# A change to a kernel

A Trainium2 kernel in Tile. Each change is traced through the code before it is run; then its result is given, and at the end why.

## The inputs

From the reference program:

~~~python
D_MODEL = 1024
BATCH = 1
SEQ = 256
DEPTH = 1
HEAD_DIM = 64
SCALE = HEAD_DIM ** -0.5
NEG_INF = -1e30
EPS = 1e-6
A_GROUPS = ((128, 1), (512, 4), (2048, 16))
A_HEADS_PER_GROUP = 4
A_HEADS = A_HEADS_PER_GROUP * len(A_GROUPS)
A_WIDTH = A_HEADS * HEAD_DIM
A_OUT = A_HEADS_PER_GROUP * HEAD_DIM
A_BLOCK = max(w // d for w, d in A_GROUPS)
LRU_WIDTH = D_MODEL // 2
LRU_BLOCKS = 8
LRU_BLOCK_DIM = LRU_WIDTH // LRU_BLOCKS
CONV_WIDTH = 4
LRU_C = 8.0
C_HEADS = 8
C_WIDTH = C_HEADS * HEAD_DIM
MOBA_BLOCK = 256
MOBA_TOPK = 3
MOBA_Q_CHUNK = 32
REL_BUCKETS = 32
REL_MAX_DIST = 2048
REL_HEADS = A_HEADS + C_HEADS
FFN_HIDDEN = -(-8 * D_MODEL // (3 * 256)) * 256
IN_SIZES = (A_WIDTH, A_WIDTH, A_WIDTH, LRU_WIDTH, LRU_WIDTH, C_WIDTH, C_WIDTH, C_WIDTH, 3 * D_MODEL)
IN_COLS = sum(IN_SIZES)
DEPTH_2 = 2
ROPE_THETA = 10000.0
Q_BLOCK = 128
A_HEADS_2 = 8
A_KV_HEADS = 2
A_WINDOW = 128
B_HEADS = 4
IDX_HEADS = 4
IDX_DIM = 64
IDX_TOPK_MAX = 256
C_HEADS_2 = 4
C_NOPE = 64
def setup_inputs(seed=0):
    out = dict(first_inputs(seed))
    for name, value in second_inputs(seed + 1).items():
        if name != "x":
            out[name + "_2"] = value
    return out
def setup_inputs(seed=0):
    import zlib
    import numpy as np
    out = dict(_drawn_inputs(seed))
    spreads = {}
    factors = {'lru_ba': 8.0,
     'lru_bx': 6.514,
     'attn_sinks_2': 5.63,
     'c_q_norm_g_2': 4.216,
     'c_kv_norm_g_2': 8.0}
    for name, (base, spread) in spreads.items():
        noise = np.random.default_rng([zlib.crc32(name.encode()), seed]).standard_normal(out[name].shape)
        drawn = base * np.exp(spread * noise) if base else spread * noise
        out[name] = jnp.asarray(drawn.astype(out[name].dtype))
    for name, factor in factors.items():
        out[name] = (out[name] * factor).astype(out[name].dtype)
    return out
~~~

## The kernel

This version passes the check below. Parts that the changes do not touch are left out, as marked.

~~~python
import math
from contextlib import ExitStack
import numpy as np
import concourse.bass as bass
import concourse.tile as tile
from concourse import mybir
F32 = mybir.dt.float32
F32R = mybir.dt.float32r
BF16 = mybir.dt.bfloat16
I32 = mybir.dt.int32
AF = mybir.ActivationFunctionType
ALU = mybir.AluOpType
AX = mybir.AxisListType
P = 128
S = 256
NT = 2
D = 1024
KT = 8
HD = 64
UNIT = 2048
# ... lines 21 to 27 left out
SLOTS = 64
C_COS, C_SIN, C_COSR, C_SINR, C_MC, C_MA, C_TRI, C_IOTA, C_G, C_T4, C_SEL, C_END = np.cumsum(
    [0, 128, 128, 64, 64, 256, 128, 128, SLOTS, 4, 16, 16]).tolist()
class Weights:
    def __init__(self, nc, dram, pool, slots):
        self.nc, self.dram = nc, dram
        self.plan, self.raws, self.ready, self.used, self.kept, self.off = [], [], [], [], [], 0
        self.free = {"raw": [], "hi": [], "lo": []}
# ... lines 36 to 41 stand in the diff
    def _slot(self, kind, phase):
        for own in (phase, None):
            for s in self.free[kind]:
                if s[2] == own:
                    return s
        return None
    def _tile(self, kind, dt, slot):
        self.free[kind].remove(slot)
        return slot[0].tile([P, UNIT], dt, tag=slot[1], name=kind, bufs=1)
    def _load(self):
        slot = self._slot("raw", self.plan[0][0])
# ... lines 53 to 56 left out
        raw = self._tile("raw", F32, slot)
# ... lines 58 to 63 left out
        phase, a, b, raw, rslot, off = self.raws[0]
# ... lines 65 to 69 left out
        hi, lo = self._tile("hi", F32R, sl[0]), self._tile("lo", F32R, sl[1])
# ... lines 71 to 87 left out
    def take(self, n=1, keep=False):
        for sl in self.used:
            self.free["hi"].append(sl[0])
            self.free["lo"].append(sl[1])
        self.used = []
        self.fill()
        u = [self.ready.pop(0) for _ in range(n)]
        if keep:
            self.kept += [r[2] for r in u]
        else:
            self.used = [r[2] for r in u]
        return [r[:2] for r in u]
    def release(self):
        self.used, self.kept = self.used + self.kept, []
class Net:
    def __init__(self, tc, ctx, ins):
        self.tc, self.nc, self.ins = tc, tc.nc, ins
        nc = self.nc
        self.V, self.A = nc.vector, nc.scalar
        self.cp, self.sp, self.xp = self.pool(ctx, "cp"), self.pool(ctx, "sp"), self.pool(ctx, "xp")
# ... lines 108 to 110 left out
        self.wt = Weights(nc, ins["W"], wp, {"raw": 3, "hi": 3, "lo": 3})
        self.ident = self.cp.tile([P, P], F32, name="ident")
        self.cst = self.cp.tile([P, C_END], F32, name="cst")
    def pool(self, ctx, name, bufs=1):
        return ctx.enter_context(self.tc.tile_pool(name=name, bufs=bufs, reuse_waits="tile"))
    def state(self, tag):
        return self.xp.tile([P, D], F32, tag=tag, name=tag, bufs=NT)
    def small(self, name, n, dt=F32, bufs=6):
        return self.sp.tile([P, n], dt, tag=f"{name}", name=name, bufs=bufs)
    def bank(self, kind):
        return self.pp.tile([P, 512], F32, tag=kind, name=f"ps_{kind}", bufs={"a": 3, "o": 1, "d": 4}[kind])
    def mm(self, o, lhsT, rhs, start, stop):
        self.nc.tensor.matmul(o, lhsT, rhs, start=start, stop=stop, skip_group_check=True)
    def mm3(self, o, xh, xl, wh, wl, start, stop):
        self.mm(o, xh, wh, start, False)
        self.mm(o, xh, wl, False, False)
        self.mm(o, xl, wh, False, stop)
    def split(self, h, l, src, scale=None):
        if scale is None:
            self.A.activation(h, src, AF.Copy)
            self.V.tensor_tensor(out=l, in0=src, in1=h.bitcast(F32), op=ALU.subtract)
        else:
            self.A.activation(h, src, AF.Copy, scale=scale)
            self.V.scalar_tensor_tensor(out=l, in0=src, scalar=scale, in1=h.bitcast(F32), op0=ALU.mult,
                                        op1=ALU.subtract)
    def rsqrt(self, v, n=1):
        V = self.V
        y, t = self.small("ry", n), self.small("rt", n)
        h = self.small("rh", n, I32)
        V.tensor_scalar(out=h, in0=v.bitcast(I32), scalar1=1, scalar2=None, op0=ALU.logical_shift_right)
        V.tensor_scalar(out=y.bitcast(I32), in0=h, scalar1=-1.0, scalar2=float(RSQRT_SEED), op0=ALU.mult, op1=ALU.add)
        for _ in range(3):
            if n == 1:
                V.scalar_tensor_tensor(out=t, in0=y, scalar=y, in1=v, op0=ALU.mult, op1=ALU.mult)
            else:
                V.tensor_tensor(out=t, in0=y, in1=y, op=ALU.mult)
                V.tensor_tensor(out=t, in0=t, in1=v, op=ALU.mult)
            V.tensor_scalar(out=t, in0=t, scalar1=-0.5, scalar2=1.5, op0=ALU.mult, op1=ALU.add)
            V.tensor_tensor(out=y, in0=y, in1=t, op=ALU.mult)
        return y
    def transposes(self, srcs):
        ps = self.bank("a")
        for i, s in enumerate(srcs):
            self.nc.tensor.transpose(ps[:s.shape[1], i * P:(i + 1) * P], s, self.ident)
        return ps
    def split_T(self, x, hl, t, ks=(0, 1), scale=None):
# ... lines 157 to 160 left out
        V = self.V
# ... lines 162 to 166 left out
        V.tensor_scalar(out=v[:, 0:1], in0=s[:, 0:1], scalar1=1.0 / D, scalar2=1e-6, op0=ALU.mult, op1=ALU.add)
        V.scalar_tensor_tensor(out=v[:, 1:2], in0=s[:, 1:2], scalar=1.0 / D, in1=v[:, 0:1], op0=ALU.mult, op1=ALU.add)
# ... lines 169 to 174 left out
def tsl(t):
    return slice(t * P, (t + 1) * P)
def flat(t):
    return t.rearrange("p a b -> p (a b)")
def body(tc, ins, out):
    with ExitStack() as ctx:
        N = Net(tc, ctx, ins)
        x = [N.state("x") for _ in range(NT)]
        for t in range(NT):
            for n in range(2):
                ns = slice(n * 512, n * 512 + 512)
                N.nc.sync.dma_start(x[t][:, ns], ins["x"][tsl(t), ns])
        N.nc.scalar.dma_start(N.ident, ins["ident"])
# ... lines 188 to 193 stand in the diff
def plan(wt):
    for w in (512,) * 6 + (256,):
        wt.want("z", (4, w), (4, w))
    wt.want("z", *[(4, 512)] * 4, (4, 512), (4, 512))
    wt.want("z", *[(4, 512)] * 6)
    wt.want("z", *[(4, 512)] * 4, (2, 1024))
# ... lines 200 to 213 left out
    tc, nc, V, A, ins, wt, mm = N.tc, N.nc, N.V, N.A, N.ins, N.wt, N.mm
# ... lines 215 to 217 left out
        tp = N.pool(ctx, "tp1", 2)
        def a4(name, dt=F32):
            return ap.tile([P, 1024], dt, tag="a4", name=name)
        def a44(name, dt=F32):
            return a4(name, dt).rearrange("p (a b) -> p a b", a=4)
        g = a4("gmix")
        nc.scalar.dma_start(g, ins["g_mix"].partition_broadcast(P))
        small = bp.tile([P, 32], F32, name="small")
# ... lines 226 to 232 left out
        xT = ([a44("xTh", F32R) for _ in range(2)], [a44("xTl", F32R) for _ in range(2)])
        for t in range(NT):
            N.rms_T(x[t], a4("sq"), g, a4("hn"), xT, t)
        xh, xl = xT
# ... lines 237 to 252 left out
        cc, cn, y, q, q2 = (bp.tile([P, 4], F32, name=f"sp{i}") for i in range(5))
        V.tensor_scalar(out=q, in0=lam, scalar1=-1.0, scalar2=None, op0=ALU.mult)
        V.tensor_tensor(out=y, in0=lam, in1=q, op=ALU.max)
        V.tensor_scalar(out=cn, in0=q, scalar1=0.0, scalar2=None, op0=ALU.max)
        A.activation(y, y, AF.Exp, scale=-1.0)
        V.tensor_scalar(out=q, in0=y, scalar1=2.0, scalar2=None, op0=ALU.add)
        V.reciprocal(q, q)
        V.tensor_tensor(out=q, in0=q, in1=y, op=ALU.mult)
        V.tensor_tensor(out=q2, in0=q, in1=q, op=ALU.mult)
        V.tensor_scalar(out=y, in0=q2, scalar1=1.0 / 19.0, scalar2=1.0 / 17.0, op0=ALU.mult, op1=ALU.add)
# ... lines 263 to 265 left out
        V.tensor_tensor(out=y, in0=y, in1=q, op=ALU.mult)
        V.scalar_tensor_tensor(out=y, in0=y, scalar=2.0, in1=cn, op0=ALU.mult, op1=ALU.add)
        V.tensor_scalar(out=cc, in0=y, scalar1=-LAM_C, scalar2=None, op0=ALU.mult)
        V.tensor_scalar(out=cn, in0=y, scalar1=LAM_C, scalar2=None, op0=ALU.mult)
# ... lines 270 to 291 left out
        pss = formB(512)
        for i in range(2):
            A.activation(xpad[:, 2 * i:2 * i + 2, 3:259], pss[i].rearrange("p (a b) -> p a b", a=2), AF.Copy)
        pss = formB(512)
# ... lines 296 to 299 left out
        dst = [(qa, i) for i in range(6)] + [(ka, i) for i in range(6)]
# ... lines 301 to 330 left out
        V.tensor_tensor(out=ig, in0=ig, in1=flat(xc), op=ALU.mult)
# ... lines 332 to 337 left out
        V.scalar_tensor_tensor(out=r_, in0=r_, scalar=1.0, in1=th, op0=ALU.add, op1=ALU.mult)
        A.activation(r_, r_, AF.Sqrt)
        V.tensor_tensor(out=ig, in0=ig, in1=r_, op=ALU.mult)
# ... lines 341 to 343 left out
        V.tensor_tensor(out=th, in0=th, in1=ge, op=ALU.mult)
# ... lines 345 to 348 left out
            PT = tp.tile([P, n, 384], F32, tag="PT", name="PT", bufs=2, padded_shape=[P, 3, 384])
            for t in range(NT):
                nk = P * (t + 1)
                lg = tp.tile([P, n, 256], F32, tag="lg", name="lg", bufs=2, padded_shape=[P, 3, 256])
# ... lines 353 to 381 left out
        mix = [N.state("m") for _ in range(NT)]
# ... lines 383 to 428 left out
        qc, kc = a4("qc"), a4("kc")
# ... lines 430 to 433 left out
        pss = formA(512)
# ... lines 435 to 438 left out
        for hp in range(4):
# ... lines 440 to 448 left out
        (wh, wl), = wt.take()
# ... lines 450 to 458 left out
def ffn_block1(N, x, mix):
    nc, V, A, ins, wt = N.nc, N.V, N.A, N.ins, N.wt
    with ExitStack() as ctx:
        ap = N.pool(ctx, "ap2", 11)
        hp = N.pool(ctx, "hp2", 2)
        ep = N.pool(ctx, "ep2")
        wt.add(ep, "f", {"raw": 1, "hi": 2, "lo": 2})
        def a4(name, dt=F32):
            return ap.tile([P, 1024], dt, tag="a4", name=name)
# ... lines 468 to 489 left out
        acc = [[N.bank("d") for _ in range(2)] for _ in range(NT)]
# ... lines 491 to 499 left out
            hf = hp.tile([P, 2, 256], F32, tag="hf", name="hf", bufs=2)
            h = [hp.tile([P, 2, 256], F32R, tag=n, name=n, bufs=3) for n in ("hh", "hl")]
# ... lines 502 to 533 left out
        for d in downs:
            down(*d)
        wt.release()
        for t in range(NT):
            for n in range(2):
                ns = slice(n * 512, n * 512 + 512)
# ... lines 540 to 546 stand in the diff
    V.memset(N.ones, 1.0)
    N.wr = cp.tile([P, KT, 32], F32, name="wr")
    nc.gpsimd.dma_start(N.wr, ins["wr"])
    N.rbias = cp.tile([P, 16], F32, name="rbias")
    nc.gpsimd.dma_start(N.rbias, ins["rbias"].partition_broadcast(P))
    N.ma = cp.tile([P, 256], F32, name="ma")
# ... lines 553 to 566 stand in the diff
            return a4(name, dt).rearrange("p (a b) -> p a b", a=4)
        def k2(name, dt=F32):
            return tp.tile([P, 512], dt, tag="k2", name=name, bufs=4)
        sink = tp.tile([P, 8], F32, name="sink", bufs=1)
        nc.gpsimd.dma_start(sink, ins["sinks"][l].partition_broadcast(P))
        nsink = tp.tile([P, 8], F32, name="nsink", bufs=1)
        V.tensor_scalar(out=nsink, in0=sink, scalar1=-1.0, scalar2=None, op0=ALU.mult)
        cg = tp.tile([P, 384], F32, name="cg", bufs=1)
        nc.gpsimd.dma_start(cg, ins["cg"][l].partition_broadcast(P))
# ... lines 576 to 582 stand in the diff
            pss = [N.bank("d") for _ in range(NT)]
            w = wt.take(2)
            for t in range(NT):
                for k in range(KT):
                    wh, wl = w[k // 4]
                    N.mm3(pss[t][:, :width], xT[0][k // 4][:, k % 4, tsl(t)], xT[1][k // 4][:, k % 4, tsl(t)],
                          wh[:, k % 4, :], wl[:, k % 4, :], k == 0, k == KT - 1)
            return pss
# ... lines 591 to 607 left out
        def four_T(r, dst, t):
            ps = N.transposes([r[:, i * P:(i + 1) * P] for i in range(4)])
            nc.any.tensor_copy(dst[:, :, tsl(t)], ps.rearrange("p (a b) -> p a b", a=4))
        def heads(r, n):
            return r.rearrange("p (h d) -> p h d", d=HD)[:, 0:n, :]
        def doubled(r):
            return r[:, 256:512].rearrange("p (k r d) -> p k r d", k=2, r=2)
        vv = tp.tile([P, NT, 448], F32, name="vv", bufs=1)
        iw = tp.tile([P, NT, 4], F32, name="iw", bufs=1)
        kc = a4("kc").rearrange("p (t c) -> p t c", t=2)
        F0, F2, F3, QC, KC = (a44(n) for n in ("F0", "F2", "F3", "QC", "KC"))
        pss = proj(484)
        for t in range(NT):
            ps = pss[t]
            A.activation(vv[:, t, 128:192], ps[:, 384:448], AF.Copy)
            A.activation(iw[:, t, :], ps[:, 448:452], AF.Copy, scale=1.0 / 16.0)
            r = k2("r")
            rope(ps[:, 0:384], t, 6, HD, C_COS, C_SIN, [(heads(r, 4), 0, 4, 1), (doubled(r), 4, 6, 2)])
# ... lines 626 to 633 stand in the diff
                r0 = (h % 2) * HD
                ps = N.bank("a")
                mm(ps[:, :nk], F0[r0:r0 + HD, h // 2, tsl(t)], F0[r0:r0 + HD, 2, :nk], True, True)
                rl = k2("rl")
                A.activation(rl[:, :nk], ps[:, :nk], AF.Relu)
                if h == 0:
                    V.tensor_scalar(out=acc[:, :nk], in0=rl[:, :nk], scalar1=iw[:, t, 0:1], scalar2=None, op0=ALU.mult)
                else:
                    V.scalar_tensor_tensor(out=acc[:, :nk], in0=rl[:, :nk], scalar=iw[:, t, h:h + 1], in1=acc[:, :nk],
                                           op0=ALU.mult, op1=ALU.add)
            V.tensor_tensor(out=acc[:, :nk], in0=acc[:, :nk], in1=mc[:, 256 - nk:], op=ALU.add)
            for _ in range(8):
                m8 = N.small("m8", 8)
                V.max(out=m8, in_=acc[:, :nk])
# ... lines 648 to 772 stand in the diff
        ns = slice(n * 512, n * 512 + 512)
        N.V.scalar_tensor_tensor(out=z[:, ns], in0=x[:, ns], scalar=ALPHA, in1=ps[n], op0=ALU.mult, op1=ALU.add,
                                 accum_out=s[:, n:n + 1])
    return s
def layer_norm(N, z, s, ln, sq, done=None):
    V, A = N.V, N.A
    m, v = N.small("zm", 1), N.small("rv", 2)
    V.tensor_scalar(out=m, in0=s[:, 0:1], scalar1=s[:, 1:2], scalar2=-1.0 / D, op0=ALU.add, op1=ALU.mult)
    A.activation(sq, z, AF.Square, bias=m, accum_out=v[:, 0:1])
    V.tensor_scalar(out=v[:, 1:2], in0=v[:, 0:1], scalar1=1.0 / D, scalar2=1e-5, op0=ALU.mult, op1=ALU.add)
    r = N.rsqrt(v[:, 1:2])
    for n in range(2):
        ns = slice(n * 512, n * 512 + 512)
        V.scalar_tensor_tensor(out=z[:, ns], in0=z[:, ns], scalar=m, in1=ln[0][:, ns], op0=ALU.add, op1=ALU.mult)
        V.scalar_tensor_tensor(out=z[:, ns], in0=z[:, ns], scalar=r, in1=ln[1][:, ns], op0=ALU.mult, op1=ALU.add)
        if done is not None:
# ... lines 789 to 899 stand in the diff
                               for g in range(4)])
            rs = slice(t * SLOTS, (t + 1) * SLOTS)
            nc.any.tensor_copy(flat(PT)[rs, :], ps[rs, :])
        base = wt.offset_next()
        y = []
        pend = []
        def down(e, h, w, ya):
            for j in range(2):
                for n in range(2):
                    ns = slice(n * 512, n * 512 + 512)
# ... lines 910 to 916 stand in the diff
                y.append(hl)
        for e in range(16):
            g = e // 4
            if e % 4 == 0:
                ya = [N.bank("d") for _ in range(2)]
            pu = N.bank("a")
            for u in range(2):
# ... lines 924 to 937 stand in the diff
            pm, pt = [], []
# ... lines 939 to 945 stand in the diff
                rs = slice(t * SLOTS, (t + 1) * SLOTS)
                V.tensor_copy(p_[rs, P:2 * P], ps[rs, :P])
                pm.append(p_[:, SLOTS:P])
                pt.append(p_[rs, P:2 * P])
            ps = N.bank("a")
            for t in range(NT):
# ... lines 952 to 960 left out
            ya = [N.bank("d") for _ in range(2)]
            for i in range(4):
                o = base + (g * 4 + i) * 3 * UNIT
                pu = N.bank("a")
                for q in range(4):
                    w = a4("ow")
# ... lines 967 to 983 stand in the diff
                V.tensor_copy(yo[:, n * 512:n * 512 + 512], ya[n])
            for t in range(NT):
                for n in range(2):
                    ns = slice(n * 512, n * 512 + 512)
                    ps = N.bank("d")
                    mm(ps, pt[t], yo[t * SLOTS:(t + 1) * SLOTS, ns], True, True)
                    V.tensor_tensor(out=z[t][:, ns], in0=z[t][:, ns], in1=ps, op=ALU.add)
        z = [N.state("x") for _ in range(NT)]
        sums = []
# ... lines 993 to 1064 left out
    qa, ka, va, xb, gb, qc, kc, vc, gates = np.split(z, np.cumsum([768, 768, 768, 512, 512, 512, 512, 512])[:8].tolist(), 1)
# ... lines 1066 to 1087 left out
        kv = ukv[l].reshape(128, 4, 128)
# ... lines 1089 to 1096 left out
    wr = np.zeros((P, KT, 32), np.float32)
# ... lines 1098 to 1115 left out
    heads = [g * 4 + j for j in range(4) for g in range(3)] + list(range(12, 20))
    kind = np.zeros((4, 20), np.float32)
# ... lines 1118 to 1129 left out
    arrays, ins = {}, {}
# ... lines 1131 to 1133 left out
        ins[name] = nc.dram_tensor(f"in_{name}_dram", a.shape, mybir.dt.from_np(a.dtype), kind="ExternalInput").ap()
# ... lines 1135 to 1139 left out
~~~

## The check

Each version is built for the chip and then run in the instruction-level simulator with its race detector on. The run must end, and the outputs must be finite and agree with the reference within bounds. A version can fail by a data race, a semaphore race, a deadlock, NaN or inf, wrong values, a read of memory that it has not written, or a refusal by the build. The simulator fills memory that was never written with NaN and refuses most reads of bytes that still belong to an earlier tile. Tile gives a tile its slot at its first write; tiles of one tag take their slots in the order in which the code first writes them, while other ready work may be reordered; a deadlock over slots is found when the kernel is built.

## Change 1, to the kernel above

~~~diff
--- before.py
+++ after.py
@@ -36,6 +36,8 @@
         self.add(pool, None, slots)
     def want(self, phase, *shapes):
         self.plan += [(phase, a, b) for a, b in shapes]
+    def own(self, kind, slot):
+        self.free[kind].append(slot)
     def add(self, pool, phase, slots):
         for kind, n in slots.items():
             self.free[kind] += [(pool, f"{kind}{i}_{phase}", phase) for i in range(n)]
@@ -188,6 +190,7 @@
         plan(N.wt)
         mix = mix_block1(N, x)
         ffn_block1(N, x, mix)
+        N.rp = N.pool(ctx, "rp")
         block2_consts(N)
         for l in range(2):
             x = block2(N, x, l, out if l == 1 else None)
@@ -540,7 +543,7 @@
                 V.tensor_tensor(out=x[t][:, ns], in0=acc[t][n], in1=x[t][:, ns], op=ALU.add)
             N.rms_T(x[t], mix[t], gl, x[t], None, t)
 def block2_consts(N):
-    nc, V, ins, cp, cst = N.nc, N.V, N.ins, N.cp, N.cst
+    nc, V, ins, cp, cst = N.nc, N.V, N.ins, N.rp, N.cst
     N.tri = cp.tile([P, P], BF16, name="tri")
     V.tensor_copy(N.tri, cst[:, C_TRI:C_TRI + P])
     N.ones = cp.tile([P, P], BF16, name="ones")
@@ -553,14 +556,15 @@
     V.tensor_copy(N.ma[:, 0:P], cst[:, C_MA:C_MA + P])
     V.tensor_copy(N.ma[:, P:256], cst[:, C_MC + P:C_MC + 256])
 def block2(N, x, l, out):
-    x1 = mixer(N, x, l)
-    return experts(N, x1, l, out)
+    x1, info = mixer(N, x, l)
+    return experts(N, x1, info, l, out)
 def mixer(N, x, l):
     nc, V, A, ins, wt, cst, mm = N.nc, N.V, N.A, N.ins, N.wt, N.cst, N.mm
     mc = cst[:, C_MC:C_MC + 256]
     with ExitStack() as ctx:
-        ap = N.pool(ctx, "ap3", 15)
+        ap = N.pool(ctx, "ap3", 11)
         tp = N.pool(ctx, "tp3", 2)
+        ep = N.pool(ctx, "ep3")
         def a4(name, dt=F32):
             return ap.tile([P, 1024], dt, tag="a4", name=name)
         def a44(name, dt=F32):
@@ -576,7 +580,8 @@
         ln = [tp.tile([P, D], F32, name=f"ln{i}", bufs=1) for i in range(2)]
         for i in range(2):
             nc.gpsimd.dma_start(ln[i], ins["ln"][l, i].partition_broadcast(P))
-        xT = tuple([a44("xT", F32R) for _ in range(2)] for _ in range(2))
+        xT = [ep.tile([P, UNIT], F32R, tag=n, name=n).rearrange("p (k a b) -> p k a b", k=2, a=4) for n in ("xh", "xl")]
+        xT = [[v[:, k] for k in range(2)] for v in xT]
         for t in range(NT):
             N.split_T(x[t], xT, t)
         def proj(width):
@@ -626,8 +631,53 @@
             kv = kc[:, t, 0:384].rearrange("p (h d) -> p h d", d=96)
             rope(ps[:, 452:484], t, 1, 32, C_COSR, C_SINR, [(kv[:, None, :, 64:96], 0, 1, 4)])
             four_T(r, F0, t)
-        bmask = []
-        for t in range(NT):
+        pss = proj(512)
+        c3 = tuple(a4(n, F32R).rearrange("p (a b) -> p a b", a=4)[:, 0:3, :] for n in ("ch", "cl"))
+        for t in range(NT):
+            ps = pss[t]
+            A.activation(vv[:, t, 0:128], ps[:, 384:512], AF.Copy)
+            cn = k2("cn")
+            s, v = N.small("ss", 2), N.small("rv", 2)
+            A.activation(cn[:, 0:256], ps[:, 0:256], AF.Square, scale=256.0 ** -0.5, accum_out=s[:, 0:1])
+            A.activation(cn[:, 256:384], ps[:, 256:384], AF.Square, accum_out=s[:, 1:2])
+            V.tensor_scalar(out=v[:, 0:1], in0=s[:, 0:1], scalar1=1e-6, scalar2=None, op0=ALU.add)
+            V.tensor_scalar(out=v[:, 1:2], in0=s[:, 1:2], scalar1=1.0 / 128.0, scalar2=1e-6, op0=ALU.mult, op1=ALU.add)
+            r = N.rsqrt(v, 2)
+            for i, (c0, c1) in enumerate(((0, 256), (256, 384))):
+                V.scalar_tensor_tensor(out=cn[:, c0:c1], in0=ps[:, c0:c1], scalar=r[:, i:i + 1], in1=cg[:, c0:c1],
+                                       op0=ALU.mult, op1=ALU.mult)
+            pt = N.transposes([cn[:, i * P:(i + 1) * P] for i in range(3)])
+            N.split(c3[0][:, :, tsl(t)], c3[1][:, :, tsl(t)], pt[:, :384].rearrange("p (a b) -> p a b", a=3))
+        wq, wk = wt.take(2)
+        for t in range(NT):
+            pq, pk = N.bank("a"), N.bank("a")
+            for k in range(2):
+                N.mm3(pq[:, :384], c3[0][:, k, tsl(t)], c3[1][:, k, tsl(t)], wq[0][:, k, :], wq[1][:, k, :], k == 0,
+                      k == 1)
+            N.mm3(pk, c3[0][:, 2, tsl(t)], c3[1][:, 2, tsl(t)], wk[0][:, 0, :], wk[1][:, 0, :], True, True)
+            qt = k2("qt")
+            qv = qt[:, 0:384].rearrange("p (h d) -> p h d", d=96)
+            A.activation(qv[:, :, 0:64], pq[:, 0:256].rearrange("p (h d) -> p h d", d=64), AF.Copy)
+            rope(pq[:, 256:384], t, 4, 32, C_COSR, C_SINR, [(qv[:, :, 64:96], 0, 4, 1)])
+            kv = kc[:, t, 0:384].rearrange("p (h d) -> p h d", d=96)
+            A.activation(kv[:, :, 0:64], pk[:, 0:256].rearrange("p (h d) -> p h d", d=64), AF.Copy)
+            V.tensor_copy(vv[:, t, 192:448], pk[:, 256:512])
+            for s, dst in ((qt, QC), (kc[:, t, :], KC)):
+                pt = N.transposes([s[:, h * 96:(h + 1) * 96] for h in range(4)])
+                nc.any.tensor_copy(dst[0:96, :, tsl(t)], pt[0:96, :].rearrange("p (a b) -> p a b", a=4))
+        pss = proj(512)
+        for t in range(NT):
+            r = k2("r")
+            rope(pss[t], t, 8, HD, C_COS, C_SIN, [(heads(r, 8), 0, 8, 1)])
+            four_T(r, F2, t)
+        pss = proj(384)
+        for t in range(NT):
+            r = k2("r")
+            rope(pss[t][:, :384], t, 6, HD, C_COS, C_SIN, [(heads(r, 4), 0, 4, 1), (doubled(r), 4, 6, 2)])
+            four_T(r, F3, t)
+        for kind, tag in (("hi", "xh"), ("lo", "xl")):
+            wt.own(kind, (ep, tag, f"a{l}"))
+        def indexer(t):
             nk = P * (t + 1)
             acc = tp.tile([P, 256], F32, tag="isc", name="isc")
             for h in range(4):
@@ -648,125 +698,158 @@
                 V.match_replace(out=acc[:, :nk], in_to_replace=m8, in_values=acc[:, :nk], imm_value=-3e38)
             V.tensor_scalar(out=acc[:, :nk], in0=acc[:, :nk], scalar1=-2e38, scalar2=NEG, op0=ALU.is_gt, op1=ALU.mult)
             V.tensor_tensor(out=acc[:, :nk], in0=acc[:, :nk], in1=mc[:, 256 - nk:], op=ALU.add)
-            bmask.append(acc[:, :nk])
-        pss = proj(512)
-        c3 = tuple(a4(n, F32R).rearrange("p (a b) -> p a b", a=4)[:, 0:3, :] for n in ("ch", "cl"))
-        for t in range(NT):
-            ps = pss[t]
-            A.activation(vv[:, t, 0:128], ps[:, 384:512], AF.Copy)
-            cn = k2("cn")
-            s, v = N.small("ss", 2), N.small("rv", 2)
-            A.activation(cn[:, 0:256], ps[:, 0:256], AF.Square, scale=256.0 ** -0.5, accum_out=s[:, 0:1])
-            A.activation(cn[:, 256:384], ps[:, 256:384], AF.Square, accum_out=s[:, 1:2])
-            V.tensor_scalar(out=v[:, 0:1], in0=s[:, 0:1], scalar1=1e-6, scalar2=None, op0=ALU.add)
-            V.tensor_scalar(out=v[:, 1:2], in0=s[:, 1:2], scalar1=1.0 / 128.0, scalar2=1e-6, op0=ALU.mult, op1=ALU.add)
-            r = N.rsqrt(v, 2)
-            for i, (c0, c1) in enumerate(((0, 256), (256, 384))):
-                V.scalar_tensor_tensor(out=cn[:, c0:c1], in0=ps[:, c0:c1], scalar=r[:, i:i + 1], in1=cg[:, c0:c1],
-                                       op0=ALU.mult, op1=ALU.mult)
-            pt = N.transposes([cn[:, i * P:(i + 1) * P] for i in range(3)])
-            N.split(c3[0][:, :, tsl(t)], c3[1][:, :, tsl(t)], pt[:, :384].rearrange("p (a b) -> p a b", a=3))
-        wq, wk = wt.take(2)
-        for t in range(NT):
-            pq, pk = N.bank("a"), N.bank("a")
-            for k in range(2):
-                N.mm3(pq[:, :384], c3[0][:, k, tsl(t)], c3[1][:, k, tsl(t)], wq[0][:, k, :], wq[1][:, k, :], k == 0,
-                      k == 1)
-            N.mm3(pk, c3[0][:, 2, tsl(t)], c3[1][:, 2, tsl(t)], wk[0][:, 0, :], wk[1][:, 0, :], True, True)
-            qt = k2("qt")
-            qv = qt[:, 0:384].rearrange("p (h d) -> p h d", d=96)
-            A.activation(qv[:, :, 0:64], pq[:, 0:256].rearrange("p (h d) -> p h d", d=64), AF.Copy)
-            rope(pq[:, 256:384], t, 4, 32, C_COSR, C_SINR, [(qv[:, :, 64:96], 0, 4, 1)])
-            kv = kc[:, t, 0:384].rearrange("p (h d) -> p h d", d=96)
-            A.activation(kv[:, :, 0:64], pk[:, 0:256].rearrange("p (h d) -> p h d", d=64), AF.Copy)
-            V.tensor_copy(vv[:, t, 192:448], pk[:, 256:512])
-            for s, dst in ((qt, QC), (kc[:, t, :], KC)):
-                pt = N.transposes([s[:, h * 96:(h + 1) * 96] for h in range(4)])
-                nc.any.tensor_copy(dst[0:96, :, tsl(t)], pt[0:96, :].rearrange("p (a b) -> p a b", a=4))
-        mix = tuple([a44("mix", F32R) for _ in range(2)] for _ in range(2))
-        def attend(blk, q, k, v, mask, scale, snk=None):
-            PT = tp.tile([P, 2, 384], F32, tag="PT", name="PT", bufs=2)
-            for t in range(NT):
-                nk = P * (t + 1)
-                lg = tp.tile([P, 2, 256], F32, tag="lg", name="lg", bufs=3)
-                m, nm, den = N.small("m", 2), N.small("nm", 2), N.small("den", 2)
+            return acc[:, :nk]
+        mix = [[a4("mix", F32R).rearrange("p (a b) -> p a b", a=8) for _ in range(2)] for _ in range(NT)]
+        def attend(t, blk, q, k, v, mask, scale, snk=None):
+            nk = P * (t + 1)
+            lg = tp.tile([P, 2, 256], F32, tag="lg", name="lg", bufs=3)
+            m, nm, den = N.small("m", 2), N.small("nm", 2), N.small("den", 2)
+            for i in range(2):
+                ps = N.bank("a")
+                mm(ps[:, :nk], q[i][:, tsl(t)], k[i][:, :nk], True, True)
+                V.tensor_tensor_reduce(out=lg[:, i, :nk], in0=ps[:, :nk], in1=mask, scale=scale, scalar=-3e38,
+                                       op0=ALU.add, op1=ALU.max, accum_out=m[:, i:i + 1])
+            if snk is not None:
+                V.scalar_tensor_tensor(out=nm, in0=m, scalar=-1.0, in1=snk[1], op0=ALU.mult, op1=ALU.min)
+                se = N.small("se", 2)
+                V.tensor_tensor(out=se, in0=nm, in1=snk[0], op=ALU.add)
+                A.activation(se, se, AF.Exp)
+            else:
+                V.tensor_scalar(out=nm, in0=m, scalar1=-1.0, scalar2=None, op0=ALU.mult)
+            for i in range(2):
+                A.activation(lg[:, i, :nk], lg[:, i, :nk], AF.Exp, bias=nm[:, i:i + 1], accum_out=den[:, i:i + 1])
+            if snk is not None:
+                V.tensor_tensor(out=den, in0=den, in1=se, op=ALU.add)
+            V.reciprocal(den, den)
+            for i in range(2):
+                V.tensor_scalar(out=lg[:, i, :nk], in0=lg[:, i, :nk], scalar1=den[:, i:i + 1], scalar2=None, op0=ALU.mult)
+            pt = N.transposes([lg[:, i, kt * P:(kt + 1) * P] for kt in range(t + 1) for i in range(2)])
+            PT = tp.tile([P, 4, P], F32, tag="PT", name="PT", bufs=3)
+            nc.any.tensor_copy(flat(PT)[:, :2 * nk], pt[:, :2 * nk])
+            po = N.bank("o")
+            for kt in range(t + 1):
                 for i in range(2):
-                    ps = N.bank("a")
-                    mm(ps[:, :nk], q[i][:, tsl(t)], k[i][:, :nk], True, True)
-                    V.tensor_tensor_reduce(out=lg[:, i, :nk], in0=ps[:, :nk], in1=mask[t], scale=scale, scalar=-3e38,
-                                           op0=ALU.add, op1=ALU.max, accum_out=m[:, i:i + 1])
-                if snk is not None:
-                    V.scalar_tensor_tensor(out=nm, in0=m, scalar=-1.0, in1=snk[1], op0=ALU.mult, op1=ALU.min)
-                    se = N.small("se", 2)
-                    V.tensor_tensor(out=se, in0=nm, in1=snk[0], op=ALU.add)
-                    A.activation(se, se, AF.Exp)
-                else:
-                    V.tensor_scalar(out=nm, in0=m, scalar1=-1.0, scalar2=None, op0=ALU.mult)
-                for i in range(2):
-                    A.activation(lg[:, i, :nk], lg[:, i, :nk], AF.Exp, bias=nm[:, i:i + 1], accum_out=den[:, i:i + 1])
-                if snk is not None:
-                    V.tensor_tensor(out=den, in0=den, in1=se, op=ALU.add)
-                V.reciprocal(den, den)
-                for i in range(2):
-                    V.tensor_scalar(out=lg[:, i, :nk], in0=lg[:, i, :nk], scalar1=den[:, i:i + 1], scalar2=None,
-                                    op0=ALU.mult)
-                pt = N.transposes([lg[:, i, kt * P:(kt + 1) * P] for kt in range(t + 1) for i in range(2)])
-                nc.any.tensor_copy(PT.rearrange("p i (k q) -> p k i q", k=3)[:, t:2 * t + 1],
-                                   pt[:, :2 * nk].rearrange("p (k i q) -> p k i q", i=2, k=t + 1))
-            po = N.bank("o")
-            for kt in range(2):
-                for i in range(2):
-                    mm(po[i * HD:(i + 1) * HD, kt * P:256], v[i][kt], PT[:, i, kt * 256:256 + kt * P], kt == 0, kt == 1)
-            N.split(mix[0][blk // 4][:, blk % 4, :], mix[1][blk // 4][:, blk % 4, :], po[:, :256])
+                    mm(po[i * HD:(i + 1) * HD, :P], v[i][kt], PT[:, 2 * kt + i, :], kt == 0, kt == t)
+            N.split(mix[t][0][:, blk, :], mix[t][1][:, blk, :], po[:, :P])
         def values(i, off):
             return [vv[:, t, off:off + HD] for t in range(NT)]
         mcs, mas = [mc[:, 128:256], mc], [N.ma[:, 128:256], N.ma]
-        def attend_c(hp):
-            attend(6 + hp, [QC[0:96, 2 * hp + i, :] for i in range(2)], [KC[0:96, 2 * hp + i, :] for i in range(2)],
-                   [values(i, 192 + (2 * hp + i) * HD) for i in range(2)], mcs, 96.0 ** -0.5)
-        def attend_a(hp):
+        def attend_c(t, hp):
+            attend(t, 6 + hp, [QC[0:96, 2 * hp + i, :] for i in range(2)], [KC[0:96, 2 * hp + i, :] for i in range(2)],
+                   [values(i, 192 + (2 * hp + i) * HD) for i in range(2)], mcs[t], 96.0 ** -0.5)
+        def attend_a(t, hp):
             kvh = hp // 2
-            attend(hp, [F2[i * HD:(i + 1) * HD, hp, :] for i in range(2)],
-                   [F3[i * HD:(i + 1) * HD, 2 + kvh, :] for i in range(2)], [values(i, kvh * HD) for i in range(2)], mas,
-                   HD ** -0.5, (sink[:, 2 * hp:2 * hp + 2], nsink[:, 2 * hp:2 * hp + 2]))
-        def attend_b(hp):
-            attend(4 + hp, [F3[i * HD:(i + 1) * HD, hp, :] for i in range(2)],
-                   [F0[i * HD:(i + 1) * HD, 3, :] for i in range(2)], [values(i, 128) for i in range(2)], bmask,
-                   HD ** -0.5)
-        attend_c(0)
-        attend_c(1)
-        pss = proj(512)
-        for t in range(NT):
-            r = k2("r")
-            rope(pss[t], t, 8, HD, C_COS, C_SIN, [(heads(r, 8), 0, 8, 1)])
-            four_T(r, F2, t)
-        pss = proj(384)
-        for t in range(NT):
-            r = k2("r")
-            rope(pss[t][:, :384], t, 6, HD, C_COS, C_SIN, [(heads(r, 4), 0, 4, 1), (doubled(r), 4, 6, 2)])
-            four_T(r, F3, t)
-        for hp in range(4):
-            attend_a(hp)
-        for hp in range(2):
-            attend_b(hp)
+            attend(t, hp, [F2[i * HD:(i + 1) * HD, hp, :] for i in range(2)],
+                   [F3[i * HD:(i + 1) * HD, 2 + kvh, :] for i in range(2)], [values(i, kvh * HD) for i in range(2)],
+                   mas[t], HD ** -0.5, (sink[:, 2 * hp:2 * hp + 2], nsink[:, 2 * hp:2 * hp + 2]))
+        def attend_b(t, hp, mask):
+            attend(t, 4 + hp, [F3[i * HD:(i + 1) * HD, hp, :] for i in range(2)],
+                   [F0[i * HD:(i + 1) * HD, 3, :] for i in range(2)], [values(i, 128) for i in range(2)], mask, HD ** -0.5)
         blocks = ((6, 7), (0, 1), (2, 3), (4, 5))
         acc = [[N.bank("d") for _ in range(2)] for _ in range(NT)]
-        w = [None] * 4
+        w = []
         def out_part(u, t):
-            if w[u] is None:
-                w[u], = wt.take(1, u > 0)
+            if t == 0:
+                w.append(wt.take(1, True)[0])
             for i, b in enumerate(blocks[u]):
                 for n in range(2):
                     ns = slice(n * 512, n * 512 + 512)
-                    N.mm3(acc[t][n], mix[0][b // 4][:, b % 4, tsl(t)], mix[1][b // 4][:, b % 4, tsl(t)],
-                          w[u][0][:, i, ns], w[u][1][:, i, ns], u == 0 and i == 0, u == 3 and i == 1)
-        for u, t in ((0, 0), (0, 1), (1, 0), (2, 0), (3, 0), (1, 1), (2, 1), (3, 1)):
-            out_part(u, t)
+                    N.mm3(acc[t][n], mix[t][0][:, b, :], mix[t][1][:, b, :], w[u][0][:, i, ns], w[u][1][:, i, ns],
+                          u == 0 and i == 0, u == 3 and i == 1)
+        x1 = [N.state("m") for _ in range(NT)]
+        info = []
+        def finish(t):
+            residual_norm(N, x[t], acc[t], x1[t], ln, a4("sq"))
+            info.append(route(N, x1[t], a4("x1T"), t))
+        for hp in range(2):
+            attend_c(0, hp)
+        for hp in range(4):
+            attend_a(0, hp)
+        b0 = indexer(0)
+        b1 = indexer(1)
+        for hp in range(2):
+            attend_b(0, hp, b0)
+        for hp in range(2):
+            attend_c(1, hp)
+        for u in range(4):
+            out_part(u, 0)
+        finish(0)
+        for hp in range(4):
+            attend_a(1, hp)
+        for hp in range(2):
+            attend_b(1, hp, b1)
+        for u in range(4):
+            out_part(u, 1)
         wt.release()
-        x1 = [N.state("m") for _ in range(NT)]
-        for t in range(NT):
-            residual_norm(N, x[t], acc[t], x1[t], ln, a4("sq"))
-    return x1
+        finish(1)
+    return x1, info
+def route(N, x1, xT, t):
+    nc, V, A, cst, mm = N.nc, N.V, N.A, N.cst, N.mm
+    iota = cst[:, C_IOTA:C_IOTA + SLOTS]
+    gidx = cst[:, C_G:C_G + 4]
+    t4 = cst[:, C_T4:C_T4 + 16].rearrange("p (i j) -> p i j", i=4)
+    sel = cst[:, C_SEL:C_SEL + 16]
+    def w16(name):
+        return N.small("w16", 16, bufs=8)
+    def w8(name):
+        return N.small("w8", 8, bufs=10)
+    xT = xT.rearrange("p (a b) -> p a b", a=8)
+    for k in range(2):
+        ps = N.transposes([x1[:, (4 * k + i) * P:(4 * k + i + 1) * P] for i in range(4)])
+        nc.any.tensor_copy(xT[:, 4 * k:4 * k + 4, :], ps.rearrange("p (a b) -> p a b", a=4))
+    ps = N.bank("a")
+    for r in range(2):
+        for q in range(4):
+            mm(ps[q * 32:q * 32 + 32, :P], N.wr[:, 4 * r + q, :], xT[:, 4 * r + q, :], r == 0, r == 1)
+    part = N.rp.tile([P, P], F32, tag="part", name="part", bufs=2)
+    V.tensor_copy(part, ps[:, :P])
+    ps = N.bank("a")
+    mm(ps[:, :16], part, sel, True, True)
+    s, b = w16("s"), w16("b")
+    A.activation(s, ps[:, :16], AF.Exp, scale=-1.0)
+    V.tensor_scalar(out=s, in0=s, scalar1=1.0, scalar2=None, op0=ALU.add)
+    V.reciprocal(s, s)
+    V.tensor_tensor(out=b, in0=s, in1=N.rbias, op=ALU.add)
+    b4 = b.rearrange("p (g i) -> p g i", g=4)
+    pr = N.small("pr", 24)
+    pr6 = pr.rearrange("p (g i) -> p g i", g=4)
+    for o, d in ((0, 1), (3, 2), (5, 3)):
+        V.tensor_tensor(out=pr6[:, :, o:o + 4 - d], in0=b4[:, :, 0:4 - d], in1=b4[:, :, d:4], op=ALU.add)
+    gs, mg = w8("gs"), w8("mg")
+    V.tensor_reduce(out=gs[:, 0:4], in_=pr6, op=ALU.max, axis=AX.X)
+    V.tensor_reduce(out=mg[:, 0:1], in_=gs[:, 0:4], op=ALU.max, axis=AX.X)
+    V.scalar_tensor_tensor(out=gs[:, 4:8], in0=gs[:, 0:4], scalar=mg[:, 0:1], in1=gidx, op0=ALU.is_equal, op1=ALU.mult)
+    V.tensor_reduce(out=mg[:, 1:2], in_=gs[:, 4:8], op=ALU.min, axis=AX.X)
+    gb = N.small("gb", 4, BF16)
+    V.tensor_scalar(out=gb, in0=gidx, scalar1=mg[:, 1:2], scalar2=None, op0=ALU.is_equal)
+    gsel = w8("gsel")
+    V.tensor_scalar(out=gsel[:, 0:4], in0=gidx, scalar1=mg[:, 1:2], scalar2=None, op0=ALU.is_equal)
+    pc = N.bank("a")
+    mm(pc[:, 0:4], N.tri, gb, True, True)
+    mm(pc[:, 4:8], N.ones, gb, False, True)
+    slot = w8("slot")
+    V.scalar_tensor_tensor(out=slot[:, 0:4], in0=pc[:, 0:4], scalar=1.0, in1=gsel[:, 0:4], op0=ALU.add, op1=ALU.mult)
+    pm = N.rp.tile([P, 5, SLOTS], F32R, tag="pm", name="pm", bufs=2)
+    nc.gpsimd.memset(pm[:, 0, :].bitcast(F32), 0.0)
+    V.tensor_tensor(out=pm[:, 1:5, :], in0=iota[:, None, :].to_broadcast([P, 4, SLOTS]),
+                    in1=slot[:, 0:4, None].to_broadcast([P, 4, SLOTS]), op=ALU.is_equal)
+    V.tensor_copy(slot[:, 4:8], pc[:, 4:8])
+    gt, eq = (N.small(z, 64, bufs=2).rearrange("p (g i j) -> p g i j", g=4, i=4) for z in ("gt", "eq"))
+    bj = b4[:, :, None, :].to_broadcast([P, 4, 4, 4])
+    bi = b4[:, :, :, None].to_broadcast([P, 4, 4, 4])
+    V.tensor_tensor(out=gt, in0=bj, in1=bi, op=ALU.is_gt)
+    V.tensor_tensor(out=eq, in0=bj, in1=bi, op=ALU.is_equal)
+    V.tensor_tensor(out=eq, in0=eq, in1=t4[:, None, :, :].to_broadcast([P, 4, 4, 4]), op=ALU.mult)
+    V.tensor_tensor(out=gt, in0=gt, in1=eq, op=ALU.add)
+    rk, gw = w16("rk"), w16("gw")
+    rk4 = rk.rearrange("p (g i) -> p g i", g=4)
+    V.tensor_reduce(out=rk4, in_=gt, op=ALU.add, axis=AX.X)
+    V.scalar_tensor_tensor(out=rk4, in0=rk4, scalar=2.0, in1=gsel[:, 0:4, None].to_broadcast([P, 4, 4]),
+                           op0=ALU.is_lt, op1=ALU.mult)
+    V.tensor_tensor_reduce(out=gw, in0=rk, in1=s, scale=1.0, scalar=0.0, op0=ALU.mult, op1=ALU.add, accum_out=mg[:, 2:3])
+    V.reciprocal(mg[:, 2:3], mg[:, 2:3])
+    V.tensor_scalar(out=gw, in0=gw, scalar1=mg[:, 2:3], scalar2=None, op0=ALU.mult)
+    return pm, gw, slot
 def residual(N, x, ps, z):
     s = N.small("zs", 2)
     for n in range(2):
@@ -789,111 +872,51 @@
             done(n)
 def residual_norm(N, x, ps, z, ln, sq):
     layer_norm(N, z, residual(N, x, ps, z), ln, sq)
-def experts(N, x1, l, out):
+def experts(N, x1, info, l, out):
     tc, nc, V, A, ins, wt, cst, mm = N.tc, N.nc, N.V, N.A, N.ins, N.wt, N.cst, N.mm
     iota = cst[:, C_IOTA:C_IOTA + SLOTS]
-    gidx = cst[:, C_G:C_G + 4]
-    t4 = cst[:, C_T4:C_T4 + 16].rearrange("p (i j) -> p i j", i=4)
-    sel = cst[:, C_SEL:C_SEL + 16]
     with ExitStack() as ctx:
-        ap = N.pool(ctx, "ap4", 16)
+        ap = N.pool(ctx, "ap4", 4)
         tp = N.pool(ctx, "tp4", 2)
-        wt.add(tp, f"m{l}", {"raw": 1})
+        wt.add(tp, f"m{l}", {"raw": 1, "hi": 1, "lo": 1})
         def a4(name, dt=F32):
             return ap.tile([P, 1024], dt, tag="a4", name=name)
-        def k2(name, dt=F32):
-            return tp.tile([P, 512], dt, tag="k2", name=name, bufs=4)
-        def w16(name):
-            return N.small("w16", 16, bufs=8)
-        def w8(name):
-            return N.small("w8", 8, bufs=10)
+        def k1(name, dt=F32):
+            return tp.tile([P, 256], dt, tag="k1", name=name, bufs=4)
         ln = [tp.tile([P, D], F32, name=f"lo{i}", bufs=1) for i in range(2)]
         for i in range(2):
             nc.gpsimd.dma_start(ln[i], ins["ln"][l, 2 + i].partition_broadcast(P))
-        xg = [a4("xg", F32R).rearrange("p (h g t s) -> p h g t s", h=2, g=4, t=2) for _ in range(KT)]
+        xg = tp.tile([P, 4, KT, 2, P], F32R, name="xg", bufs=1)
         gws = N.small("gws", 16)
-        pw, pc = N.bank("o"), N.bank("a")
-        PM, gates, slots = [], [], []
-        for t in range(NT):
-            xT = a4("x1T").rearrange("p (a b) -> p a b", a=8)
-            for k in range(2):
-                ps = N.transposes([x1[t][:, (4 * k + i) * P:(4 * k + i + 1) * P] for i in range(4)])
-                nc.any.tensor_copy(xT[:, 4 * k:4 * k + 4, :], ps.rearrange("p (a b) -> p a b", a=4))
-            hl = a4("x1h", F32R), a4("x1l", F32R)
+        hls = [tp.tile([P, UNIT], F32R, tag=f"x{n}", name=f"x{n}", bufs=1) for n in "hl"]
+        for t in range(NT):
+            pm, gw, slot = info[t]
+            hl = [h[:, t * D:(t + 1) * D] for h in hls]
             for n in range(2):
                 ns = slice(n * 512, n * 512 + 512)
                 N.split(hl[0][:, ns], hl[1][:, ns], x1[t][:, ns])
-            ps = N.bank("a")
-            for r in range(2):
-                for q in range(4):
-                    mm(ps[q * 32:q * 32 + 32, :P], N.wr[:, 4 * r + q, :], xT[:, 4 * r + q, :], r == 0, r == 1)
-            part = k2("part")
-            V.tensor_copy(part[:, :P], ps[:, :P])
-            ps = N.bank("a")
-            mm(ps[:, :16], part[:, :P], sel, True, True)
-            s, b = w16("s"), w16("b")
-            A.activation(s, ps[:, :16], AF.Exp, scale=-1.0)
-            V.tensor_scalar(out=s, in0=s, scalar1=1.0, scalar2=None, op0=ALU.add)
-            V.reciprocal(s, s)
-            V.tensor_tensor(out=b, in0=s, in1=N.rbias, op=ALU.add)
-            b4 = b.rearrange("p (g i) -> p g i", g=4)
-            pr = N.small("pr", 24)
-            pr6 = pr.rearrange("p (g i) -> p g i", g=4)
-            for o, d in ((0, 1), (3, 2), (5, 3)):
-                V.tensor_tensor(out=pr6[:, :, o:o + 4 - d], in0=b4[:, :, 0:4 - d], in1=b4[:, :, d:4], op=ALU.add)
-            gs, mg = w8("gs"), w8("mg")
-            V.tensor_reduce(out=gs[:, 0:4], in_=pr6, op=ALU.max, axis=AX.X)
-            V.tensor_reduce(out=mg[:, 0:1], in_=gs[:, 0:4], op=ALU.max, axis=AX.X)
-            V.scalar_tensor_tensor(out=gs[:, 4:8], in0=gs[:, 0:4], scalar=mg[:, 0:1], in1=gidx, op0=ALU.is_equal,
-                                   op1=ALU.mult)
-            V.tensor_reduce(out=mg[:, 1:2], in_=gs[:, 4:8], op=ALU.min, axis=AX.X)
-            gb = N.small("gb", 4, BF16)
-            V.tensor_scalar(out=gb, in0=gidx, scalar1=mg[:, 1:2], scalar2=None, op0=ALU.is_equal)
-            gsel = w8("gsel")
-            V.tensor_scalar(out=gsel[:, 0:4], in0=gidx, scalar1=mg[:, 1:2], scalar2=None, op0=ALU.is_equal)
-            mm(pc[:, t * 8:t * 8 + 4], N.tri, gb, t == 0, True)
-            mm(pc[:, t * 8 + 4:t * 8 + 8], N.ones, gb, False, True)
-            slot = w8("slot")
-            V.scalar_tensor_tensor(out=slot[:, 0:4], in0=pc[:, t * 8:t * 8 + 4], scalar=1.0, in1=gsel[:, 0:4],
-                                   op0=ALU.add, op1=ALU.mult)
-            pm = tp.tile([P, 5, SLOTS], F32R, tag="pm", name="pm")
-            nc.gpsimd.memset(pm[:, 0, :].bitcast(F32), 0.0)
-            V.tensor_tensor(out=pm[:, 1:5, :], in0=iota[:, None, :].to_broadcast([P, 4, SLOTS]),
-                            in1=slot[:, 0:4, None].to_broadcast([P, 4, SLOTS]), op=ALU.is_equal)
             for k in range(KT):
                 ps = N.bank("d")
                 for i in range(2):
                     mm(ps[:, i * 256:i * 256 + 256], hl[i][:, k * P:(k + 1) * P], flat(pm[:, 1:5, :]), i == 0, True)
-                src = ps.rearrange("p (h g s) -> p h g s", h=2, g=4)
+                src = ps.rearrange("p (h g s) -> p g h s", h=2, g=4)
+                dst = xg[:, :, k, :, t * SLOTS:(t + 1) * SLOTS]
                 if k % 2:
-                    V.tensor_copy(xg[k][:, :, :, t, :], src)
+                    V.tensor_copy(dst, src)
                 else:
-                    A.activation(xg[k][:, :, :, t, :], src, AF.Copy)
-            gt, eq = (N.small(z, 64).rearrange("p (g i j) -> p g i j", g=4, i=4) for z in ("gt", "eq"))
-            bj = b4[:, :, None, :].to_broadcast([P, 4, 4, 4])
-            bi = b4[:, :, :, None].to_broadcast([P, 4, 4, 4])
-            V.tensor_tensor(out=gt, in0=bj, in1=bi, op=ALU.is_gt)
-            V.tensor_tensor(out=eq, in0=bj, in1=bi, op=ALU.is_equal)
-            V.tensor_tensor(out=eq, in0=eq, in1=t4[:, None, :, :].to_broadcast([P, 4, 4, 4]), op=ALU.mult)
-            V.tensor_tensor(out=gt, in0=gt, in1=eq, op=ALU.add)
-            rk, gw = w16("rk"), w16("gw")
-            rk4 = rk.rearrange("p (g i) -> p g i", g=4)
-            V.tensor_reduce(out=rk4, in_=gt, op=ALU.add, axis=AX.X)
-            V.scalar_tensor_tensor(out=rk4, in0=rk4, scalar=2.0, in1=gsel[:, 0:4, None].to_broadcast([P, 4, 4]),
-                                   op0=ALU.is_lt, op1=ALU.mult)
-            V.tensor_tensor_reduce(out=gw, in0=rk, in1=s, scale=1.0, scalar=0.0, op0=ALU.mult, op1=ALU.add,
-                                   accum_out=mg[:, 2:3])
-            V.reciprocal(mg[:, 2:3], mg[:, 2:3])
-            V.tensor_scalar(out=gw, in0=gw, scalar1=mg[:, 2:3], scalar2=None, op0=ALU.mult)
+                    A.activation(dst, src, AF.Copy)
+            pw = N.bank("a")
+            rs = slice(t * SLOTS, (t + 1) * SLOTS)
             for g in range(4):
-                mm(pw[t * SLOTS:(t + 1) * SLOTS, 4 * g:4 * g + 4], pm[:, 1 + g, :].bitcast(F32), gw[:, 4 * g:4 * g + 4],
-                   g == 0, True)
-            PM.append(pm)
-            gates.append(gw)
-            slots.append(slot)
-        V.tensor_copy(gws, pw[:, 0:16])
+                mm(pw[rs, 4 * g:4 * g + 4], pm[:, 1 + g, :].bitcast(F32), gw[:, 4 * g:4 * g + 4], g == 0, True)
+            V.tensor_copy(gws[rs, :], pw[rs, 0:16])
+        for kind, tag in (("hi", "xh"), ("lo", "xl")):
+            wt.own(kind, (tp, tag, f"m{l}"))
+        PM, gates, slots = zip(*info)
+        cm = N.small("cm", 4)
         cmax = N.small("cmax", 1, I32)
-        V.tensor_reduce(out=cmax, in_=pc[:, 0:16].rearrange("p (t c) -> p t c", t=2)[:, :, 4:8], op=ALU.max, axis=AX.XY)
+        V.tensor_tensor(out=cm, in0=slots[0][:, 4:8], in1=slots[1][:, 4:8], op=ALU.max)
+        V.tensor_reduce(out=cmax, in_=cm, op=ALU.max, axis=AX.X)
         PT = tp.tile([P, 4, P], F32R, name="PTm", bufs=1)
         for t in range(NT):
             ps = N.transposes([flat(PM[t][:, 1 - t + g:2 + g, :]).bitcast(F32) if t else PM[t][:, 1 + g, :].bitcast(F32)
@@ -910,7 +933,7 @@
                     N.mm3(ya[n], h[0][:, tsl(j)], h[1][:, tsl(j)], w[0][:, j, ns], w[1][:, j, ns], e % 4 == 0 and j == 0,
                           e % 4 == 3 and j == 1)
             if e % 4 == 3:
-                hl = a4("yh", F32R), a4("yl", F32R)
+                hl = [xg[:, e // 4, 4 * i:4 * i + 4].rearrange("p k h s -> p (k h s)") for i in range(2)]
                 for n in range(2):
                     ns = slice(n * 512, n * 512 + 512)
                     N.split(hl[0][:, ns], hl[1][:, ns], ya[n])
@@ -924,14 +947,13 @@
                 (wh, wl), = wt.take()
                 for k in range(4):
                     kk = u * 4 + k
-                    N.mm3(pu, xg[kk][:, 0, g].rearrange("p t s -> p (t s)"), xg[kk][:, 1, g].rearrange("p t s -> p (t s)"),
-                          wh[:, k, :], wl[:, k, :], kk == 0, kk == 7)
-            hf = k2("hf")
-            A.activation(hf[:, 0:256], pu[:, 0:256], AF.Silu)
-            V.scalar_tensor_tensor(out=hf[:, 0:256], in0=hf[:, 0:256], scalar=gws[:, e:e + 1], in1=pu[:, 256:512],
+                    N.mm3(pu, xg[:, g, kk, 0, :], xg[:, g, kk, 1, :], wh[:, k, :], wl[:, k, :], kk == 0, kk == 7)
+            hf = k1("hf")
+            A.activation(hf, pu[:, 0:256], AF.Silu)
+            V.scalar_tensor_tensor(out=hf, in0=hf, scalar=gws[:, e:e + 1], in1=pu[:, 256:512],
                                    op0=ALU.mult, op1=ALU.mult)
             ps = N.transposes([hf[:, tsl(j)] for j in range(2)])
-            h = k2("hh", F32R)[:, 0:256], k2("hl", F32R)[:, 0:256]
+            h = k1("hh", F32R), k1("hl", F32R)
             N.split(h[0], h[1], ps[:, 0:256])
             down(e, h, wt.take()[0], ya)
         def overflow(g, z):
@@ -939,7 +961,7 @@
             for t in range(NT):
                 s2 = N.small("s2", 1)
                 V.tensor_scalar(out=s2, in0=slots[t][:, g:g + 1], scalar1=-float(SLOTS), scalar2=None, op0=ALU.add)
-                p_ = k2("opm")
+                p_ = k1("opm")
                 V.memset(p_[:, 0:SLOTS], 0.0)
                 V.tensor_scalar(out=p_[:, SLOTS:P], in0=iota, scalar1=s2, scalar2=None, op0=ALU.is_equal)
                 ps = N.transposes([p_[:, (1 - t) * SLOTS:P]])
@@ -967,17 +989,18 @@
                     nc.sync.dma_start(w, ins["W"][:, o + q * 1024:o + q * 1024 + 1024])
                     for k in range(2):
                         mm(pu, xo[:, 2 * q + k, :], w[:, k * 512:k * 512 + 512], q == 0 and k == 0, q == 3 and k == 1)
-                hf = k2("ohf")
-                A.activation(hf[:, 0:256], pu[:, 0:256], AF.Silu)
-                V.scalar_tensor_tensor(out=hf[:, 0:256], in0=hf[:, 0:256], scalar=gw[:, g * 4 + i:g * 4 + i + 1],
+                hf = k1("ohf")
+                A.activation(hf, pu[:, 0:256], AF.Silu)
+                V.scalar_tensor_tensor(out=hf, in0=hf, scalar=gw[:, g * 4 + i:g * 4 + i + 1],
                                        in1=pu[:, 256:512], op0=ALU.mult, op1=ALU.mult)
                 ps = N.transposes([hf[:, tsl(j)] for j in range(2)])
-                V.tensor_copy(hf[:, 256:512], ps[:, 0:256])
+                hT = k1("ohT")
+                V.tensor_copy(hT, ps[:, 0:256])
                 for j in range(2):
                     w = a4("ow")
                     nc.sync.dma_start(w, ins["W"][:, o + 2 * UNIT + j * 1024:o + 2 * UNIT + j * 1024 + 1024])
                     for n in range(2):
-                        mm(ya[n], hf[:, 256 + j * P:256 + (j + 1) * P], w[:, n * 512:n * 512 + 512], i == 0 and j == 0,
+                        mm(ya[n], hT[:, tsl(j)], w[:, n * 512:n * 512 + 512], i == 0 and j == 0,
                            i == 3 and j == 1)
             yo = a4("oy")
             for n in range(2):
~~~

### Trace

1. Hunks in order.
- `Weights.own`: appends a slot to `free[kind]`.
- `body`: new pool `rp`, opened after `ffn_block1`.
- `block2_consts`: `tri`, `ones`, `wr`, `rbias`, `ma` move from `cp` to `rp`.
- `block2`/`mixer`: returns `info`; `ap3` bufs 15 to 11; new pool `ep3`.
- `xT`: two `[P, UNIT]` F32R tiles in `ep`, tags `xh`, `xl`.
- Projections moved ahead; `ep` tags handed to `wt` under phase `a{l}`; `indexer(t)`.
- `attend` per token tile, `PT` `[P,4,P]` bufs 3; `mix[t][hi/lo]`; `acc` takes four "d" banks; new order with `finish`; new `route` ("a" banks, `part`, `pm` in `rp`).
- `experts`: `ap4` 16 to 4, tag `k1` bufs 4, one `xg` tile of `[P,4,8,2,128]`, `hls` handed to `wt`, `cmax` from `slots`.
- `down` writes `y` into `xg`; `k1` replaces `k2`; overflow gains `hT`.

2. Does `out_part` find four hi/lo slots? `w.append(wt.take(1, True)[0])` keeps all four units until `wt.release()`. The global pool has 3 hi and 3 lo. The fourth pair comes from `wt.own(kind, (ep, tag, f"a{l}"))`, and `_slot` returns it only if the unit's phase equals `a{l}`. The old code took u=0 without keep and so needed three. The plan lines for block 2 are left out, and the diff does not touch `plan`. The experts phase `f"m{l}"` is confirmed by the old `wt.add(tp, f"m{l}", ...)`. The phase `a{l}` has no printed confirmation. With a mismatch, the fourth `self.ready.pop(0)` would meet an empty list at build. The printed lines do not decide this.

3. Prefetch with a matching phase. After the last `proj`, `used` holds two global slots. The first keep take frees them; `fill` has 3 global plus `ep`, enough for four units. `_tile` makes `ep.tile([P, UNIT], F32R, tag="xh", bufs=1)`, same size as the `xT` tile. `own` is called after `proj(384)`, the last reader of `xT`, so the release precedes the new write without a cycle.

4. Can a slot of a closed pool be reused? After `wt.release()` the `ep` slot moves to `used`, then to `free` at the next take with phase `a{l}`. `_slot` matches only the own phase or `None`; later units carry `m{l}` or the next layer's phase. `ffn_block1` returns its "f" slots by this same route. A unit of phase `m0` prefetched in the mixer lands only in a `None` slot. In `experts`, `wt.add` gives tags `hi0_m0`, `lo0_m0` and `own` follows the gather loop, the last reader of `hls`. The match on phase closes this.

5. Tag `a4` in `ap3`, 11 slots. First writes: `kc`, F0, ch, cl, QC, KC, F2, F3: eight, of which `kc`, ch, cl die after the `wq, wk` loop. Live in attention: F0, F2, F3, QC, KC, plus four `mix` tiles (`mix[1]` first written by `attend_c(1, hp)`): nine. QC and KC die after `attend_c(1, 1)`. `finish(0)` adds `sq` and `x1T`: at most 11 even with no release counted for QC/KC. `finish(1)` follows the death of `mix[0]` and `sq`. The count fits.

6. PSUM "d", four banks. `acc[0]` is first written in `out_part(0,0)`, after all `proj` banks are read. `acc[1]` takes the other two. `attend`, `indexer` and `route` use only "a" and "o". `residual` reads `acc[t]` after `u == 3 and i == 1`. Each `acc[t][n]` has its own bank, start at `u == 0 and i == 0`.

7. `attend` indices. t=0: nk 128, transposes i=0,1 fill 256 columns = `2 * nk`. t=1: order (kt0,i0),(kt0,i1),(kt1,i0),(kt1,i1), 512 columns, read as `PT[:, 2 * kt + i, :]`. `po` rows 0:64 and 64:128 each start at `kt == 0`. The Trainium skill page "PSUM — Partial Sum Buffer" states that a start clears bits only on the quadrants written, so i=1 leaves i=0's group intact. `split` reads `po[:, :P]`, all written. All eight `blk` values (6,7; 0..3; 4,5) are written for each t before `out_part`.

8. Tag `isc`, bufs 2: `b0` and `b1` both live, exactly two tiles per layer. Mask shapes `mcs[t]`, `mas[t]` are nk wide.

9. Small tags across `route` and `experts`. `w16` bufs 8: s, b, rk, gw per route, eight per layer. Layer 1's first `s` needs one free slot, and layer 0's first `s` is long dead; `gw` of layer 0 dies in layer 0's experts. `w8` bufs 10: gs, mg, gsel, slot, eight per layer, same argument. `gt`, `eq` now bufs 2, one each per route. `pm` bufs 2 holds both tiles until their transposes into `PT` in the experts; layer 1's `memset` needs no more than these read. No cycle arises.

10. `route` banks. `pc`: `mm(pc[:, 0:4], ..., True, True)` clears the bank on 128 partitions, then `mm(pc[:, 4:8], ..., False, True)` overwrites on clear bits. `slot[:, 4:8]` is copied from it; `cm` is the max of both tiles, then reduced into I32 `cmax`, as before from fp32. `part` is fully written from four 32-row quadrants. `pw[rs, ...]` with `g == 0` starting each fresh bank; only `pw[rs, 0:16]` is read, matching partitions in and out.

11. `xg` layout. `dst = xg[:, :, k, :, t*64:(t+1)*64]` is (g 4, h 2, s 64); `src` is "p g h s": equal shapes, three free dims. Read `xg[:, g, kk, 0, :]` gives 128 slots (t, s), as before. `y` for group g overwrites `xg[:, g, 0:4]` and `[:, g, 4:8]`, 4·2·128 = 1024 columns each, at `e % 4 == 3`, in `down`, called after that expert's up matmuls. Group g's inputs are no longer read by the main loop; Tile orders the write after those reads. Lines 952 to 960 are left out; `xo` there is a separate name, and `gates` suggests it is rebuilt from `x1`.

12. Tag `k1`, four slots. Main loop: hf, hh, hl per expert; hf dies at the transposes; `pend` appears unused in the printed lines. Overflow: two `opm` tiles stay live through `pt[t]` to the end; `hf` and `hT` take the other two, and `hf` of i+1 needs only `hf` of i released. `p_[rs, P:2*P]` fits 256 columns.

13. Tag `a4` in `ap4`, four slots. Overflow holds `xo` (if an `a4`) for all i, `ow` cycles, `yo` comes last. Other `a4` uses after line 993 are left out; y no longer needs eight slots and `xg` none.

14. Space. Mixer: `ap3` −16 KiB, `ep3` +16 KiB, `PT` 6 KiB as before, `rp` adds `pm` 2.5 KiB and `part` 1 KiB; `gt`/`eq` save 2 KiB. Experts: old 64 + k2 8 + pm 2.5; new 16 + xg 32 + hls 16 + hi/lo 16 + k1 4 = 84, about +10 KiB. The total cannot be formed; the mixer needed 60 KiB plus a larger `tp3`, which suggests room.

15. Weighing. No printed line produces a certain fault. Open points are the phase name `a{l}`, the four `a4` slots in unseen overflow code and the experts' space. The riskiest new access is the `split` into `xg[:, e // 4, ...]`, closed by `if e % 4 == 3:` with `down` placed after the group's last `mm3`. The forecast is a pass.

Verdict before the run: it passes the check (chance of passing: 62 in 100).

### Result

The version passed the check.

## Why change 1 passed

A near version failed with a data race:

~~~text
PsumBankConflict: PSUM bank conflict (core 0): PE WRITE(ps_a_5026) and the earlier PE WRITE(ps_a_5026) both use PSUM bank 2, partitions 0-31, and nothing orders them: the earlier instruction is PE instruction #3081 and engine PE is only synchronized with PE instructions through #3073. PSUM collision: two Tensor Engine matmuls from different row tiles (stationary operands at SBUF partitions 0 and 64, tiling mode 64x128) write the same PSUM bank quadrant (partitions 0-127 and 0-127) without ordering. The PE array runs different row tiles of one tiling mode concurrently; on trn2 this is NRT error 1004 (PSUM_COLLISION) at 4 or more fp32 columns per matmul and silently wrong sums at 1-2 columns.
[cut]
~~~

From that version to this one:

~~~diff
--- before.py
+++ after.py
@@ -703,12 +703,11 @@
         def attend(t, blk, q, k, v, mask, scale, snk=None):
             nk = P * (t + 1)
-            ps = N.bank("a")
             lg = tp.tile([P, 2, 256], F32, tag="lg", name="lg", bufs=3)
             m, nm, den = N.small("m", 2), N.small("nm", 2), N.small("den", 2)
             for i in range(2):
-                mm(ps[:, i * 256:i * 256 + nk], q[i][:, tsl(t)], k[i][:, :nk], i == 0, True)
-            for i in range(2):
-                V.tensor_tensor_reduce(out=lg[:, i, :nk], in0=ps[:, i * 256:i * 256 + nk], in1=mask, scale=scale,
-                                       scalar=-3e38, op0=ALU.add, op1=ALU.max, accum_out=m[:, i:i + 1])
+                ps = N.bank("a")
+                mm(ps[:, :nk], q[i][:, tsl(t)], k[i][:, :nk], True, True)
+                V.tensor_tensor_reduce(out=lg[:, i, :nk], in0=ps[:, :nk], in1=mask, scale=scale, scalar=-3e38,
+                                       op0=ALU.add, op1=ALU.max, accum_out=m[:, i:i + 1])
             if snk is not None:
                 V.scalar_tensor_tensor(out=nm, in0=m, scalar=-1.0, in1=snk[1], op0=ALU.mult, op1=ALU.min)
~~~

The fragile place is the pair of score matmuls in the rewritten `attend`. `attend_a` passes `F2[i * HD:(i + 1) * HD, hp, :]` as `q[i]`, so the stationary operands start at partitions 0 and 64, 64 rows each: two row tiles. `attend_b` does the same with `F3`.

The deciding rule is in the message and in the Trainium skill page "PSUM — Partial Sum Buffer", which agree: different row tiles may not write one bank quadrant at once, and software must keep them apart.

The line that keeps it right is `ps = N.bank("a")` inside `for i in range(2):`, as in the code before the change. Each head gets its own PSUM tile, and a slot is reused only after `tensor_tensor_reduce` has read it.

The near version hoisted that line and wrote `ps[:, i * 256:i * 256 + nk]`: disjoint columns, one bank, partitions 0-127 both times, with no reader between the writes. This fits the message: one tile `ps_a_5026`, operands at partitions 0 and 64, mode 64x128. The pair is likely the first `attend_a`, since `attend_c` reads both heads from `[0:96]`.

The shared `po` bank differs: `po[i * HD:(i + 1) * HD, :P]` uses column tiles on disjoint partitions, which the same page allows. A chip run: not run.

The trace in hindsight. No single step decided it. Steps 5, 6, 9 and 12 closed the slot counts, and steps 7, 8 and 11 the indices. Step 7 checked `PT` and `po` but never the score matmuls, so the per-head `ps = N.bank("a")` and the row-tile rule went unexamined; step 15 named the `split` into `xg` as riskiest instead.

Steps 2 and 3 rested on left-out `plan` lines, steps 11 and 13 on left-out overflow and tail code, and step 14 on a guess ("suggests room"). The pass settles, for the build and simulator, the phase `a{l}`, the four `a4` slots in `ap4` and the space.

To carry over. When attention over head pairs is rewritten, check the start partition of each matmul's stationary operand: matmuls of one tiling mode from different row tiles, such as partitions 0 and 64, must not write the same PSUM bank quadrant without an ordering between them, even when their columns are disjoint.
